# A change to a kernel

A Trainium2 kernel in Tile. Each change is traced through the code before it is run; then its result is given, and at the end why.

## The inputs

From the reference program:

~~~python
D_MODEL = 1024
BATCH = 1
SEQ = 256
DEPTH = 4
CTX_LEN = 256
GRID_W = 64
N_MIXERS = 3
WIDTH = D_MODEL
POOL_WINDOWS = (2, 4, 8, 16)
N_POOL_GROUPS = 4
POOL_GROUP = WIDTH // N_POOL_GROUPS
HEAD_DIM = 64
N_HEADS = WIDTH // HEAD_DIM
WIN_ROWS_MAX = 8
WIN_COLS = 16
CONV_WIDTH = 3
EPS = 1e-6
N_POOL_LAYERS = (DEPTH + 2) // 3
N_NA_LAYERS = (DEPTH + 1) // 3
N_CONV_LAYERS = DEPTH // 3
DEPTH_2 = 2
CHUNK = 64
D_HEAD = 64
QBLOCK = 128
ROPE_THETA = 10000.0
A_HEADS = 4
A_DV = 2 * D_HEAD
B_HEADS = 8
B_LOOKBACK = 8
B_BAND = (B_LOOKBACK + 1) * CHUNK
B_MAX_REL = 256
B_REL_SIZE = CHUNK + B_MAX_REL
C_HEADS = 4
C_DV = 2 * D_HEAD
N_BRANCH = 3
D_FF = 2816
A_QK = A_HEADS * 2 * D_HEAD
A_V = A_HEADS * A_DV
B_QKV = B_HEADS * D_HEAD
C_QK = C_HEADS * D_HEAD
C_V = C_HEADS * C_DV
SPLITS = (A_QK, A_QK, A_V, B_QKV, B_QKV, B_QKV, C_QK, C_QK, C_V, C_V, N_BRANCH * D_MODEL)
IN_COLS = sum(SPLITS)
_drawn_inputs = setup_inputs
def setup_inputs(seed=0):
    out = dict(first_inputs(seed))
    for name, value in second_inputs(seed + 1).items():
        if name != "x":
            out[name + "_2"] = value
    return out
def setup_inputs(seed=0):
    import zlib
    import numpy as np
    out = dict(_drawn_inputs(seed))
    spreads = {}
    factors = {'norm_g': 2.746,
     'na_rpb': 8.0,
     'conv_db': 8.0,
     'ffn1_norm_2': 3.905,
     'a_q_norm_2': 7.157,
     'a_k_norm_2': 6.998,
     'a_lambda_k1_2': 3.426,
     'a_subln_2': 13.165,
     'b_q_norm_2': 8.0,
     'b_k_norm_2': 8.0,
     'c_out_norm_2': 6.845,
     'ffn2_norm_2': 3.981,
     'b_rel_bias_2': 3.465}
    for name, (base, spread) in spreads.items():
        noise = np.random.default_rng([zlib.crc32(name.encode()), seed]).standard_normal(out[name].shape)
        drawn = base * np.exp(spread * noise) if base else spread * noise
        out[name] = __import__('jax').numpy.asarray(drawn.astype(out[name].dtype))
    for name, factor in factors.items():
        out[name] = (out[name] * factor).astype(out[name].dtype)
    return out
~~~

## The kernel

This version passes the check below. Parts that the changes do not touch are left out, as marked.

~~~python
import math
from contextlib import ExitStack
import numpy as np
import concourse.bass as bass
import concourse.tile as tile
from concourse import mybir
from concourse._compat import with_exitstack
F32 = mybir.dt.float32
F32R = mybir.dt.float32r
I32 = mybir.dt.int32
AF = mybir.ActivationFunctionType
ALU = mybir.AluOpType
AX = mybir.AxisListType
PSUM = bass.MemoryType.PSUM
P = 128
D = 1024
S = 256
KD = D // P
DEPTH = 4
DFF = 2816
KF = DFF // P
EPS = 1e-6
NEG = -1.0e30
HEAD = 64
CALL_LATE = 1
ADA_LATE = 7.0
LATE_A = 9.0
# ... lines 28 to 33 stand in the diff
MIX_A = 8.0
N_MM = 4
N_SC = 2
N_MS = 2
BK_N2 = 2
BK_N3 = 0
ST0 = 1
ST1 = 1
ST2 = 3
ST3 = 3
ST4 = 5
# ... lines 45 to 50 stand in the diff
H3 = 0.6
G1 = 3.0
G2 = 6.0
G3 = 0.4
BK_A2 = 0
BK_A3 = 2
# ... lines 57 to 74 left out
RAW_BUFS = 5
W_BUFS = 6
AHEAD = 5
def _consts():
# ... lines 79 to 92 left out
    for p in range(P):
        lo = min(max(63 - p % 64 - 8, 0), 48)
        nm[p, lo:lo + 16] = 0.0
# ... lines 96 to 113 left out
class _Unit:
    __slots__ = ("kind", "ap", "a", "b", "fn", "raw", "hi", "lo", "done")
    def __init__(self, kind, ap, a, b, fn=None):
        self.kind, self.ap, self.a, self.b, self.fn = kind, ap, a, b, fn
        self.raw = self.hi = self.lo = None
        self.done = False
@with_exitstack
def kernel_body(ctx: ExitStack, tc: tile.TileContext, I, csmall, cdec, out, stop=None):
    nc = tc.nc
    V, A, G, T = nc.vector, nc.scalar, nc.gpsimd, nc.tensor
    ctx.enter_context(tc.manual_schedule())
    per = ctx.enter_context(tc.tile_pool(name="per", bufs=1))
    wp = ctx.enter_context(tc.tile_pool(name="wp", bufs=1))
    sm = ctx.enter_context(tc.tile_pool(name="sm", bufs=2))
    psp = ctx.enter_context(tc.tile_pool(name="psp", bufs=1, space=PSUM))
    def mmb():
        return psp.tile([P, 512], F32, tag="mm", bufs=int(N_MM), name="mm")
# ... lines 131 to 136 left out
    units = []
    pos = {"emit": 0, "use": 0, "base": 0, "limit": None, "hold": None}
    def pump_dma():
        while pos["base"] < len(units) and units[pos["base"]].done:
            pos["base"] += 1
        n = 0
        i = pos["base"]
        while i < len(units) and n < RAW_BUFS:
            u = units[i]
            if u.kind != "call" and not u.done:
                n += 1
                if u.raw is None:
                    u.raw = wp.tile([P, u.a, u.b], F32, tag="raw", bufs=RAW_BUFS, name="raw")
                    nc.sync.dma_start(out=u.raw, in_=u.ap)
            i += 1
    def emit_next():
        u = units[pos["emit"]]
        pos["emit"] += 1
        if u.kind == "w":
            u.hi = wp.tile([P, u.a, u.b], F32R, tag="whi", bufs=W_BUFS, name="whi")
            u.lo = wp.tile([P, u.a, u.b], F32R, tag="wlo", bufs=W_BUFS, name="wlo")
# ... lines 158 to 165 left out
    def emit_to(i):
        while pos["emit"] < min(i, len(units)):
            emit_next()
# ... lines 169 to 180 left out
    def get():
        while units[pos["use"]].kind != "w":
            pos["use"] += 1
        fill()
        u = units[pos["use"]]
        pos["use"] += 1
        return u
# ... lines 188 to 216 left out
    def later(us, fn):
        clock["n"] += 1
        pend.append((clock["now"] + us, clock["n"], fn))
        pend.sort(key=lambda x: x[:2])
    def flush():
        while pend:
            pend.pop(0)[2]()
    def tick(us):
        clock["now"] += us
        while pend and pend[0][0] <= clock["now"]:
            pend.pop(0)[2]()
        for x in list(side):
            x.due += us * x.rate
            while x.due >= 1.0 and x.live:
                x.due -= 1.0
                x.step()
    def mm(o, lhsT, rhs, start, stop):
        T.matmul(o, lhsT=lhsT, rhs=rhs, start=start, stop=stop, skip_group_check=True)
    def mm3(o, lh, ll, rh, rl, start, stop):
        mm(o, lh, rh, start, False)
        mm(o, lh, rl, False, False)
        mm(o, ll, rh, False, stop)
    def halves(b):
        return [b[:, 0:256], b[:, 256:512]]
    def fm_unit(outs, u, kk, nk, rh, rl, n, fresh=None, k0=0):
        for m in range(2):
            c = slice(m * P, (m + 1) * P)
            for k in range(u.a):
                mm3(outs[m], u.hi[:, k, c], u.lo[:, k, c], rh(kk + k), rl(kk + k),
                    kk + k == k0 and (n != 256 or m == 0 if fresh is None else fresh), kk + k == (k0 - 1) % nk)
            tick(u.a * 0.327 * n / 256)
# ... lines 248 to 263 left out
        outs = two_outs(n)
# ... lines 265 to 270 left out
    def pair_units(W):
        us = w_cols(W, D, range(0, D, 256))
        return [us[4 * p + q] for p in range(2) for q in (0, 2, 1, 3)]
    def fm_pair(rh, rl):
        outs = [two_outs(256), two_outs(256)]
# ... lines 276 to 279 left out
    def tm_unit(banks, u, kk, xh, xl, tts):
        for tt in tts:
# ... lines 282 to 287 left out
            tick(u.a * 0.327)
    def tm_chunk(xh, xl, ntt):
        banks = [mmb() for _ in range(ntt // 2)]
        kk = 0
        while kk < KD:
            u = get()
# ... lines 294 to 296 left out
    def split(hi, lo, src):
        A.copy(hi, src)
        V.tensor_tensor(lo, src, hi.bitcast(F32), op=ALU.subtract)
# ... lines 300 to 309 left out
    HH = per.tile([P, KD, 516], F32R, name="HH")
    HL = per.tile([P, KD, 516], F32R, name="HL")
# ... lines 312 to 315 left out
    YH, YL = HH[:, :, 260:516], HL[:, :, 260:516]
    xr = xc[:, :, 0:256]
    PR = {}
    rows2 = []
    nrow2 = 0
    for nm, n in (("pool_scale", 16), ("conv_dw", 24), ("conv_db", 8), ("final_g", 8),
                  ("ffn1_norm_2", 16), ("mix_norm_2", 16), ("ffn2_norm_2", 16),
                  ("a_subln_2", 2), ("c_out_norm_2", 8)):
        rows2.append((nm, nrow2, n))
        PR[nm] = par2[:, nrow2:nrow2 + n]
        nrow2 += n
    for nm in ("b_q_norm_2", "b_k_norm_2"):
        PR[nm] = par2[:, nrow2:nrow2 + 2]
        nrow2 += 2
    PR["norm_g"] = par1[:, 0:32]
    adab = par1[:, 32:128].rearrange("p (l f) -> p l f", l=DEPTH)
# ... lines 332 to 337 left out
    def rsqrt(dst, src, mul, n):
        a = sm.tile([P, 32], F32, tag="rs_a", name="rs_a")[:, 0:n]
        t = sm.tile([P, 32], F32, tag="rs_t", name="rs_t")[:, 0:n]
        V.tensor_scalar(a, src, -mul / 4.5, -EPS / 4.5, op0=ALU.mult, op1=ALU.add)
# ... lines 342 to 349 left out
    def acc_sq(pool, tags, j, src, n, scale=None):
        if j == 0:
            sums[tags[0]] = pool.tile([P, 2, n], F32, tag=tags[0], name=tags[0])
            dst = sums[tags[0]]
        else:
            dst = pool.tile([P, 2, n], F32, tag=tags[1], name=tags[1])
        if scale is None:
            A.activation(dst, src, AF.Square)
        else:
            for m in range(2):
                A.activation(dst[:, m, :], src[:, m, :], AF.Square, scale=scale[:, m:m + 1])
        if j:
            V.tensor_tensor(sums[tags[0]], sums[tags[0]], dst, op=ALU.add)
    sums = {}
    def sum_cols(pool, tag, n):
        acc = sums.pop(tag)
        s1 = pool.tile([P, n], F32, tag="accs", name="accs")
        V.tensor_tensor(s1, acc[:, 0, :], acc[:, 1, :], op=ALU.add)
        b = msb()
        for tt in range(n // P):
            mm(b[:, tt:tt + 1], s1[:, tt * P:(tt + 1) * P], ones[:, 0:1], tt == 0, True)
# ... lines 371 to 376 left out
    def spread(n, dst, dg):
        b = msb()
        mm(b[:, 0:n], ones, dg.rearrange("p t q -> p (t q)"), True, True)
        A.copy(dst[:, 0:n], b[:, 0:n])
    def norm_cols(pool, n, tag="acc"):
        ss = sum_cols(pool, tag, n)
        rsqrt(rcol[:, 0:n // P], ss, 1.0 / D, n // P)
    def silu2(pool, dst, ps, n):
        th = pool.tile([P, n], F32, tag="th", bufs=2, name="th")
        A.activation(th, ps, AF.Tanh, scale=0.5)
        V.scalar_tensor_tensor(dst, th, 1.0, ps, op0=ALU.add, op1=ALU.mult)
    fb = ctx.enter_context(ExitStack())
    ap_ = fb.enter_context(tc.tile_pool(name="ada", bufs=1))
    cst_c = ap_.tile([P, KD, 32], F32, name="cst_c")
# ... lines 391 to 418 stand in the diff
            turn()
            cols()
        else:
            for us, fn in zip(when, (rows_, turn, cols)):
                later(us, fn)
    def ada_ap(i, k, blk):
# ... lines 425 to 444 stand in the diff
        for k in range(KD):
            def fn(raw, k=k):
                if k == 0:
                    hold["b"] = scb()
                for q in range(2):
                    j = 2 * (k % 2) + q
                    mm(hold["b"][32 * j:32 * j + 32, :], cst_c[:, k, :], raw[:, 0, q * 512:q * 512 + 512],
                       k < 2, k >= KD - 2)
            res.append(_Unit("fn", ada_ap(i, k, blk), 1, D, fn))
        res.append(_Unit("call", None, 0, 0, lambda: ada_cols(
            i, hold["b"], P, [(2, 8 * blk + 4 * j, (32 * j, 64 + 32 * j)) for j in range(2)])))
        return res
    open_ = []
    def ada_dve(i, blk):
        res, hold = [], {}
        for k in range(KD):
            def fn(raw, k=k):
                cc = csil[:, k:k + 1]
                if k == 0:
                    while len(open_) > 1:
                        open_[0]()
                    hold["a"] = ap_.tile([P, D], F32, tag="ada_acc", bufs=2, name="ada_acc")
                    V.tensor_scalar(hold["a"], raw[:, 0, :], cc, None, op0=ALU.mult)
                else:
                    V.scalar_tensor_tensor(hold["a"], raw[:, 0, :], cc, hold["a"], op0=ALU.mult, op1=ALU.add)
                if k == KD - 1:
                    open_.append(sums_)
            res.append(_Unit("fn", ada_ap(i, k, blk), 1, D, fn))
        def sums_():
# ... lines 474 to 477 left out
            for j in range(2):
                mm(b[32 * j:32 * j + 32, :], sel, hold["a"][:, 512 * j:512 * j + 512], True, True)
            ada_cols(i, b, 64, [(1, 8 * blk + 4 * j, (32 * j,)) for j in range(2)])
        res.append(_Unit("call", None, 0, 0, lambda: later(ADA_LATE, sums_)))
        return res
    def w_units(W, rows, c0, cb=256, kmax=4):
        res = []
        for k0 in range(0, rows // P, kmax):
            a = min(kmax, rows // P - k0)
            ap = W[k0 * P:(k0 + a) * P, c0:c0 + cb].rearrange("(k p) n -> p k n", p=P)
            res.append(_Unit("w", ap, a, cb))
        return res
    def w_cols(W, rows, cols):
        return [u for c in cols for u in w_units(W, rows, c)]
    def mixed(main, extra, weights=None):
        if weights is None:
            weights = [1] * len(main)
        res, e, late, t = [], 0, [], 0.0
        for q, u in enumerate(main):
            res.append(u)
            t += weights[q]
            late = [(n - 1, x) for n, x in late]
            while late and late[0][0] <= 0:
                res.append(late.pop(0)[1])
            while e < int(t / sum(weights) * len(extra) + 1e-6):
                if extra[e].kind == "call":
                    late.append((CALL_LATE, extra[e]))
                else:
                    res.append(extra[e])
                e += 1
        return res + [x for _, x in late]
    def pool_units(j, flat):
        cols = range(0, 2048, 256) if flat else [c + 256 * g for g in (3, 2, 1, 0) for c in (0, 1024)]
        grp = [_Unit("w", I["pool_w_grp"][j, 2 * g:2 * g + 2].rearrange("g (k p) n -> p (g k) n", p=P), 4, 256)
               for g in range(2)]
        wo = I["pool_w_out"][j]
# ... lines 514 to 526 stand in the diff
    na = [u for j in range(4) for c in (1024, 2048, 0) for u in w_units(nw, D, c + 256 * j)]
    na += w_cols(nw, D, range(3072, 4096, 256)) + pair_units(I["na_w_out"][0])
    weights = [2, 2, 2, 2, 1, 1] * 4 + [W_GATE] * 8 + [W_OUT] * 8
    units += na[:int(NA_PLAIN)] + mixed(na[int(NA_PLAIN):], ada_dve(1, 2) + [u for blk in range(3) for u in ada_dve(2, blk)]
                            + ada_dve(3, 0) + ada_dve(3, 1), weights[int(NA_PLAIN):])
    cw = I["conv_w_in"][0]
    cv = w_cols(cw, D, [c + 256 * j for j in range(4) for c in (1024, 2048, 3072, 0)])
    units += mixed(cv + pair_units(I["conv_w_out"][0]), [])
    pin, grp, pout = pool_units(1, False)
    units += pin[:10] + grp[1:] + pin[10:] + [pout[1], pout[3]] + grp[:1] + [pout[q] for q in (5, 7, 0, 2, 4, 6)]
    def ffn_units(nm, l):
        res = []
        for j in range(DFF // 256):
            res += w_units(I[nm + "_w_gate_2"][l], D, 256 * j) + w_units(I[nm + "_w_up_2"][l], D, 256 * j)
        return res + w_cols(I[nm + "_w_down_2"][l], DFF, range(0, D, 256))
    def mix_units(l):
        w = I["w_in_2"][l]
        res = w_cols(w, D, (0, 1024, 512, 1280, 256, 2560, 768, 2816, 1536, 2048, 1792, 2304, 4096, 4352,
                            3072, 3328, 3584, 3840))
        for i in range(3):
            wb = I["w_branch_" + "abc"[i] + "_2"][l]
            for j in range(4):
                res += w_units(w, D, 4608 + 1024 * i + 256 * j) + w_units(wb, 512, 256 * j)
        return res + w_cols(I["w_out_2"][l], D, range(0, D, 256))
    for l in range(2):
        units += ffn_units("ffn1", l) + mix_units(l) + ffn_units("ffn2", l)
# ... lines 553 to 567 left out
    with tc.tile_pool(name="start", bufs=1) as sp:
        G.memset(ones, 1.0)
        G.memset(cst_c, 0.0)
# ... lines 571 to 573 left out
        A.dma_start(out=crow[0:8, :], in_=I["c"].rearrange("a (k p) -> (a k) p", p=P))
        A.dma_start(out=crow[8:16, :], in_=I["c_ctx"].rearrange("(k p) -> k p", p=P))
        nc.sync.dma_start(out=cst, in_=csmall)
        xt = sp.tile([P, 4, D], F32, name="xt")
        nc.sync.dma_start(out=xt[:, 0:2, :], in_=I["x"][0].rearrange("(t p) f -> p t f", p=P))
        nc.sync.dma_start(out=xt[:, 2:4, :], in_=I["ctx"][0].rearrange("(t p) f -> p t f", p=P))
        r1 = sp.tile([P, P], F32, name="r1")
        r2 = ap_.tile([P, P], F32, name="r2")
        A.dma_start(out=r1[0:32, :], in_=flat_rows(I["norm_g"]))
        A.dma_start(out=r1[32:128, :], in_=flat_rows(I["ada_b"]))
        for nm, r0, n in rows2:
            G.dma_start(out=r2[r0:r0 + n, :], in_=flat_rows(I[nm]))
        r0 = rows2[-1][1] + rows2[-1][2]
        for nm in ("b_q_norm_2", "b_k_norm_2"):
            for hh in range(2):
                G.dma_start(out=r2[r0:r0 + 2, hh * 64:hh * 64 + 64], in_=I[nm])
# ... lines 590 to 596 left out
        A.activation(th, cr, AF.Tanh, scale=0.5)
        V.scalar_tensor_tensor(th, th, 1.0, cr, op0=ALU.add, op1=ALU.mult)
        V.tensor_scalar(csil, th, 0.5, None, op0=ALU.mult)
        V.tensor_copy(cst_c[:, :, 0], csil[:, 0:8])
        V.tensor_copy(cst_c[:, :, 1], csil[:, 8:16])
        ss = sp.tile([P, 4], F32, name="ss")
        junk = sp.tile([P, D], F32, name="junk")
        for tt in range(4):
            A.activation(junk, xt[:, tt, :], AF.Square, accum_out=ss[:, tt:tt + 1])
        for m in range(KD):
            b = mmb()
            for tt in range(4):
                T.transpose(b[:, tt * P:(tt + 1) * P], xt[:, tt, m * P:(m + 1) * P], ident)
            V.tensor_copy(xc[:, m, :], b)
        rsqrt(rcol, ss, 1.0 / D, 4)
        dg = diag(sp, 512, rcol)
        emit_to(3)
        spread(512, rb, dg)
        emit_to(6)
# ... lines 616 to 624 stand in the diff
            if m < KD:
                V.tensor_tensor(xs[:, m, :], xs[:, m, :], rb[:, sl], op=ALU.mult)
                A.activation(HH[:, m, sl], xs[:, m, :], AF.Identity, bias=mods[i][:, s, m:m + 1])
            if m:
                q = m - 1
                V.scalar_tensor_tensor(HL[:, q, sl], xs[:, q, :], mods[i][:, s, q:q + 1],
                                       HH[:, q, sl].bitcast(F32), op0=ALU.add, op1=ALU.subtract)
        for m in range(KD + 1):
            later(us + gap * m, lambda m=m: step(m))
    def h_start(m, pool):
        u = pool.tile([P, 1024], F32, tag="y", bufs=2, name="y")
        for s in range(2):
            sl = slice(256 * s, 256 * s + 256)
            t = U[:, m, s, 8:264]
            g, sh = mods[0][:, s, 8 + m:9 + m], mods[0][:, s, m:m + 1]
            G.tensor_scalar(u[:, sl], t, g, sh, op0=ALU.mult, op1=ALU.add)
            A.activation(HH[:, m, sl], t, AF.Identity, scale=g, bias=sh)
        V.tensor_tensor(HL[:, m, 0:512], u[:, 0:512], HH[:, m, 0:512].bitcast(F32), op=ALU.subtract)
    def residual(i, j, outs, n, s0=0):
        m_ = mods[i]
        for m in range(2):
            ft = 2 * j + m
            for s in range(s0, s0 + n // 256):
                sl = slice(s * 256, s * 256 + 256)
                V.scalar_tensor_tensor(xc[:, ft, sl], outs[m][:, sl], m_[:, s, 16 + ft:17 + ft], xc[:, ft, sl],
                                       op0=ALU.mult, op1=ALU.add)
    def hx(n):
        return lambda k: HH[:, k, 0:n]
    def hl(n):
        return lambda k: HL[:, k, 0:n]
    def pool_scale05(pp, j):
        sc05 = pp.tile([P, KD], F32, name="sc05")
        V.tensor_scalar(sc05, PR["pool_scale"][:, 8 * j:8 * j + 8], 0.5, None, op0=ALU.mult)
# ... lines 658 to 661 left out
    def pool_means(pp, U, g, ns):
        up = U[:, 2 * g:2 * g + 2]
        E = V if ns == 2 else G
        cur = pp.tile([P, 2, ns, 272], F32, tag="sa", name="sa")
        E.tensor_tensor(cur[:, :, :, 1:272], up[:, :, :, 0:271], up[:, :, :, 1:272], op=ALU.add)
        lo_, hi_ = 1, 272
        for lev in range(g):
            d = 1 << lev
            tg = "sb" if lev % 2 == 0 else "sa"
            nxt = pp.tile([P, 2, ns, 272], F32, tag=tg, name=tg)
# ... lines 672 to 675 left out
        for m in range(2):
            for e0, c0 in ((0, 8), (8, 256)):
                E.tensor_tensor(cur[:, m, :, c0:c0 + 8], cur[:, m, :, c0:c0 + 8],
                                edge[:, g:g + 1, e0:e0 + 8].to_broadcast([P, ns, 8]), op=ALU.mult)
# ... lines 680 to 685 left out
    def pool_groups(pp, n, z, sc05, SG, OH, OL, order, bank=None):
        rest = None
        for at, g in enumerate(order):
            if at % 2 == 0:
                u = get()
            outs = two_outs(n) if bank is None else halves(bank())
            k0 = 2 * (g % 2)
            for m in range(2):
                c = slice(m * P, (m + 1) * P)
                for k in range(2):
                    zh, zl = z(2 * g + k)
                    mm3(outs[m], u.hi[:, k0 + k, c], u.lo[:, k0 + k, c], zh, zl, k == 0 and (n == 512 or m == 0), k == 1)
            y = pp.tile([P, 2, n], F32, tag="y", bufs=2, name="y")
            for m in range(2):
                ft = 2 * g + m
                V.scalar_tensor_tensor(y[:, m, :], outs[m], sc05[:, ft:ft + 1], SG[:, ft, :], op0=ALU.mult, op1=ALU.mult)
                A.copy(OH[:, ft, 0:n], y[:, m, :])
            if rest is not None:
                rest()
            def rest(g=g, y=y):
                o = slice(2 * g, 2 * g + 2)
                V.tensor_tensor(OL[:, o, 0:n], y, OH[:, o, 0:n].bitcast(F32), op=ALU.subtract)
        rest()
    def norm_half(s, pool):
        b = msb()
        for q in range(2):
            c0 = 256 * s + q * P
            mm(b[:, q:q + 1], rb[:, c0:c0 + P], ones[:, 0:1], q == 0, True)
        rsqrt(rcol[:, 2 * s:2 * s + 2], b[:, 0:2], 1.0 / D, 2)
# ... lines 715 to 719 left out
    def spread_half(s):
        b = msb()
        mm(b[:, 0:256], ones, halfdg[s], True, True)
        A.copy(rb[:, 256 * s:256 * s + 256], b[:, 0:256])
    halfdg = {}
    with tc.tile_pool(name="l0", bufs=1) as pp:
        SG = pp.tile([P, KD, 512], F32, name="SG")
        ZH = pp.tile([P, 4, 512], F32R, name="ZH")
        ZL = pp.tile([P, 4, 512], F32R, name="ZL")
        zs = {}
        pool_edges(U)
        def means(g, outs):
            for m in range(2):
                A.copy(U[:, 2 * g + m, :, 8:264], outs[m].rearrange("p (s t) -> p s t", s=2))
            pool_means(pp, U, g, 2)
            pool_less(U, g)
        def pooled(g):
            for m in range(2):
# ... lines 738 to 765 stand in the diff
            A.copy(par2[:, 0:nrow2], b[:, 0:nrow2])
# ... lines 767 to 778 stand in the diff
        for g in range(4):
            outs = fm_chunk(KD, hx(512), hl(512), 512)
            for m in range(2):
                silu2(pp, SG[:, 2 * g + m, :], outs[m], 512)
            if g < 2:
                pooled(g)
        pooled(2)
        pooled(3)
        pool_groups(pp, 512, lambda ft: zs[ft], sc05_[0], SG, HH, HL, (0, 1, 2, 3))
        sums_ = None
        for jj in range(2):
            outs = fm_chunk(KD, hx(512), hl(512), 512)
            residual(0, jj, outs, 512)
            acc_sq(pp, ("sa", "sb"), jj, xc[:, 2 * jj:2 * jj + 2, :], 512)
        acc = sums.pop("sa")
        us = get_held(4)
        both = [two_outs(512), two_outs(512)]
        for s in (1, 0):
            sl = slice(256 * s, 256 * s + 256)
            for jj in range(2, 4):
                outs = both[jj - 2]
                for q in range(2):
                    fm_unit([o[:, sl] for o in outs], us[2 * jj - 4 + q], 4 * q, KD, lambda k: HH[:, k, sl],
                            lambda k: HL[:, k, sl], 256, s == 1)
                    if s == 0:
                        let_go()
                def update(s=s, jj=jj, outs=outs, sl=sl):
                    residual(0, jj, outs, 256, s)
                    sq = pp.tile([P, 2, 256], F32, tag="sb", name="sb")
                    A.activation(sq, xc[:, 2 * jj:2 * jj + 2, sl], AF.Square)
                    V.tensor_tensor(acc[:, :, sl], acc[:, :, sl], sq, op=ALU.add)
                if s == 0 and jj == 2:
                    later(UPD_LATE, update)
                else:
                    update()
            V.tensor_tensor(rb[:, sl], acc[:, 0, sl], acc[:, 1, sl], op=ALU.add)
            if s == 1:
                flush()
                for m in range(KD):
                    G.tensor_scalar(xc[:, m, sl], xc[:, m, sl], mods[1][:, 1, 8 + m:9 + m], None, op0=ALU.mult)
                later(H1, lambda: norm_half(1, pp))
                later(H2, lambda: spread_half(1))
                make_h(1, 1, xc[:, :, sl], H2 + .3, H3)
        flush()
    l0x.close()
    if stop == 0:
        with tc.tile_pool(name="dbg", bufs=1) as dbg:
# ... lines 826 to 828 left out
    with tc.tile_pool(name="l1", bufs=1) as np_:
        kT = np_.tile([P, KD, 512], F32, name="kT")
        qT = np_.tile([P, KD, 256], F32, name="qT")
        vv = np_.tile([P, 4, D], F32, name="vv")
        oT = xc[:, :, 256:512]
        rpb = I["na_rpb"]
        ready, done = [0], [0]
        def na_bias(h):
            t = np_.tile([P, 640], F32, tag="nb", bufs=2, name="nb")
            tv = t[:, 0:384].rearrange("p (i c) -> p i c", c=64)
            for half in range(2):
                off = rpb.offset + (h * 15 + 5 - half) * 31 + 15 - 63
                src = bass.AP(rpb.tensor, off, [[1, 64], [31, 6], [1, 64]])
                G.dma_start(out=tv[64 * half:64 * half + 64], in_=src)
            G.memset(t[:, 384:640], 0.0)
            G.tensor_tensor(tv, tv, namask.unsqueeze(1).to_broadcast([P, 6, 64]), op=ALU.add)
            return t
        def na_gen():
# ... lines 847 to 849 left out
            def s1(n):
# ... lines 851 to 853 left out
                mm(sc, qT[pb:pb + 64, ft, t * P:(t + 1) * P], kT[pb:pb + 64, ft, :], True, True)
# ... lines 855 to 860 left out
                V.tensor_tensor_reduce(out=L.rearrange(two, a=2), in0=sc.rearrange(two, a=2), in1=bz,
                                       scale=-1.0, scalar=3.0e38, op0=ALU.add, op1=ALU.min, accum_out=mx[:, 0:1])
                A.activation(L, L, AF.Exp, scale=-1.0, bias=mx[:, 0:1], accum_out=mx[:, 1:2])
# ... lines 864 to 872 left out
            def s2(n):
# ... lines 874 to 880 left out
                A.copy(wt[h][:, :, t * P:(t + 1) * P], b.rearrange("p (k q) -> p k q", k=4))
# ... lines 882 to 905 left out
        for j in range(4):
            xh, xl = lambda k, tt: HH[:, k, tt * P:(tt + 1) * P], lambda k, tt: HL[:, k, tt * P:(tt + 1) * P]
            if j == 0:
# ... lines 909 to 911 left out
                us = get_held(4)
# ... lines 913 to 963 left out
    nrm = ctx.enter_context(tc.tile_pool(name="nrm", bufs=1, side="right"))
    dgs = {}
    def norm_a():
        norm_cols(nrm, 256)
        dgs["t"] = diag(nrm, 256, rcol)
    def norm_b():
# ... lines 970 to 984 left out
    def to_next(i):
        def tail(jj):
            operand(jj, mods[i][:, 0, 8:16])
            acc_sq(nrm, ("acc", "sq"), jj, xr[:, 2 * jj:2 * jj + 2, :], 256)
        return tail
    def in_chunks(n, step, between=None):
        later(IN_A, norm_a)
        later(IN_B, norm_b)
        first = None
        for q in range(n):
            outs = fm_chunk(KD, hx(258), hl(258), 258)
# ... lines 996 to 998 left out
            if q == 1:
                flush()
                step(0, first)
            step(q, outs)
            if between is not None and q in between:
                between[q]()
    def normed(pool, outs):
        t = pool.tile([P, 2, 256], F32, tag="nt", bufs=3, name="nt")
        col = sm.tile([P, 2], F32, tag="ncol", bufs=4, name="ncol")
        for m in range(2):
            A.copy(col[:, m:m + 1], outs[m][:, 256:257])
# ... lines 1010 to 1013 left out
    if stop == 1:
        with tc.tile_pool(name="dbg", bufs=1) as dbg:
# ... lines 1016 to 1018 left out
    with tc.tile_pool(name="l2", bufs=1) as cp:
        dw = PR["conv_dw"].rearrange("p (w f) -> p w f", w=3)
        kept = {}
        def conv_step(n, outs):
# ... lines 1023 to 1028 left out
            elif q == 1:
# ... lines 1030 to 1033 left out
                for m in range(2):
# ... lines 1035 to 1037 left out
                    A.activation(cv[:, m, :], zp[:, m, 1:257], AF.Identity, scale=dw[:, 1, ft:ft + 1],
                                 bias=PR["conv_db"][:, ft:ft + 1])
# ... lines 1040 to 1043 left out
            elif q == 2:
# ... lines 1045 to 1048 left out
                A.activation(sg, t, AF.Tanh, scale=0.5)
# ... lines 1050 to 1058 left out
        flush()
        shift_cols(3)
        layer_out(2, to_next(3))
    if stop == 2:
        with tc.tile_pool(name="dbg", bufs=1) as dbg:
# ... lines 1064 to 1068 left out
    fnp = fnx.enter_context(tc.tile_pool(name="fnp", bufs=1, side="right"))
    fg = PR["final_g"]
    gmul = nrm.tile([P, KD], F32, tag="gmul", name="gmul")
    V.tensor_tensor(gmul, fg, PR["ffn1_norm_2"][:, 0:8], op=ALU.mult)
    with tc.tile_pool(name="l3", bufs=1) as pp:
        sc05 = pool_scale05(pp, 1)
        U = pp.tile([P, KD, 1, 272], F32, name="U")
        SG = pp.tile([P, KD, 256], F32, name="SG")
        OH, OL = pp.tile([P, KD, 256], F32R, name="OH"), pp.tile([P, KD, 256], F32R, name="OL")
        pool_edges(U)
        def pool_step(q, outs):
            g = 3 - q // 2
            t, col = normed(pp, outs)
            if q % 2 == 0:
                for m in range(2):
                    A.activation(U[:, 2 * g + m, 0, 8:264], t[:, m, :], AF.Identity, bias=col[m])
                pool_means(pp, U, g, 1)
                def rest():
                    if rests.pop(g, None):
# ... lines 1088 to 1094 stand in the diff
                sg = SG[:, 2 * g:2 * g + 2, :]
                A.activation(sg, t, AF.Tanh, scale=0.5)
                V.scalar_tensor_tensor(sg, sg, 1.0, t, op0=ALU.add, op1=ALU.mult)
        rests = {}
        def groups(order, bank):
            for g in order:
                rests.get(g, int)()
            pool_groups(pp, 256, lambda ft: (YH[:, ft, :], YL[:, ft, :]), sc05, SG, OH, OL, order, bank)
        def out_half(c, k0):
            fm_unit(outs[c], get(), k0, KD, lambda k: OH[:, k, :], lambda k: OL[:, k, :], 256, None, 4)
        in_chunks(8, pool_step, {4: lambda: groups((3, 2), msb)})
        outs = [two_outs(256) for _ in range(4)]
        out_half(0, 4)
        out_half(1, 4)
        groups((1, 0), msb)
        out_half(2, 4)
        out_half(3, 4)
        for jj in range(4):
            out_half(jj, 0)
# ... lines 1114 to 1121 stand in the diff
        rsqrt(rcol[:, 0:2], ss, 1.0 / D, 2)
        a = fnp.tile([P, 2], F32, tag="fn_a", name="fn_a")
        r1c = rcol[:, 0:2]
        V.tensor_tensor(a, ss2, r1c, op=ALU.mult)
        V.tensor_tensor(a, a, r1c, op=ALU.mult)
        r2c = fnp.tile([P, 2], F32, tag="r2c", name="r2c")
        rsqrt(r2c, a, 1.0 / D, 2)
        V.tensor_tensor(r2c, r2c, r1c, op=ALU.mult)
        dgs["t"] = diag(nrm, 256, r2c)
        dgs["f"] = diag(fnp, 256, rcol)
    def final_norm_b():
        spread(256, rb, dgs["t"])
        rb1 = fnp.tile([P, 256], F32, tag="rb1", name="rb1")
        spread(256, rb1, dgs["f"])
        def rest():
            for m in range(KD):
# ... lines 1138 to 1144 stand in the diff
            for j in range(4):
                out_tile(j, dbg)
        return
    rbb = rb[:, 0:256].unsqueeze(1).to_broadcast([P, 2, 256])
    def residual2(j, gnext, pool):
        if gnext is None:
            later(OUT_LATE, lambda: out_tile(j, pool))
# ... lines 1152 to 1158 stand in the diff
            def up(j, gb, ub):
                t1 = fp.tile([P, 2, 256], F32, tag="t1", bufs=2, name="t1")
                V.tensor_tensor(t1, gb, rbb, op=ALU.mult)
                th = fp.tile([P, 2, 256], F32, tag="th", bufs=2, name="th")
                A.activation(th, t1, AF.Tanh, scale=0.5)
                V.scalar_tensor_tensor(t1, th, 1.0, t1, op0=ALU.add, op1=ALU.mult)
                V.tensor_tensor(t1, ub, t1, op=ALU.mult)
                split(UH[:, 2 * j:2 * j + 2, :], UL[:, 2 * j:2 * j + 2, :], t1)
            first = []
# ... lines 1168 to 1173 stand in the diff
                    up(*first)
                ub = fm_bank(KD, hx(256), hl(256))
                if j:
                    up(j, gb, ub)
                else:
                    first = (j, gb, ub)
            for j in range(4):
                b = fm_bank(KF, lambda k: UH[:, k, :], lambda k: UL[:, k, :])
                y = fp.tile([P, 2, 256], F32, tag="t1", bufs=2, name="t1")
                V.scalar_tensor_tensor(y, b, 0.25, rbb, op0=ALU.mult, op1=ALU.mult)
                xj = xr[:, 2 * j:2 * j + 2, :]
                V.tensor_tensor(xj, xj, y, op=ALU.add)
                residual2(j, gnext, fp)
            flush()
    def tables(l):
        def tabt(tag, shape):
            return tabp.tile(shape, F32, tag=tag, name=tag)
        gn = tabt("gn", [P, 2, HEAD])
        tabs = tabt("tabs", [P, 2, 2, 2, HEAD])
        for q, nm in enumerate(("a_q_norm_2", "a_k_norm_2")):
            G.dma_start(out=gn[:, q, :], in_=I[nm][l:l + 1, :].to_broadcast([P, HEAD]))
            g1 = gn[:, q:q + 1, :].to_broadcast([P, 2, HEAD])
            V.tensor_tensor(tabs[:, q, 0], c2, g1, op=ALU.mult)
            V.tensor_tensor(tabs[:, q, 1, :, 0:32], s2[:, :, 0:32], g1[:, :, 32:64], op=ALU.mult)
            V.tensor_tensor(tabs[:, q, 1, :, 32:64], s2[:, :, 32:64], g1[:, :, 0:32], op=ALU.mult)
        lam_init = 0.8 - 0.6 * math.exp(-0.3 * l)
        lv = tabt("lv", [P, 4, HEAD])
        for q, nm in enumerate(("a_lambda_q1_2", "a_lambda_k1_2", "a_lambda_q2_2", "a_lambda_k2_2")):
            G.dma_start(out=lv[:, q, :], in_=I[nm][l:l + 1, :].to_broadcast([P, HEAD]))
        le = tabt("le", [P, 2])
        nlam = tabt("nlam", [P, 1])
        lj = tabt("lj", [P, HEAD])
        for q in range(2):
            V.tensor_tensor_reduce(out=lj, in0=lv[:, 2 * q, :], in1=lv[:, 2 * q + 1, :], scale=1.0, scalar=0.0,
                                   op0=ALU.mult, op1=ALU.add, accum_out=le[:, q:q + 1])
        A.activation(le, le, AF.Exp)
        V.tensor_tensor(nlam, le[:, 1:2], le[:, 0:1], op=ALU.subtract)
        V.tensor_scalar(nlam, nlam, -lam_init, None, op0=ALU.add)
        gcol = tabt("gcol", [P, 8])
        V.tensor_scalar(gcol[:, 0:1], PR["a_subln_2"][:, l:l + 1], 1.0 - lam_init, None, op0=ALU.mult)
        V.scalar_tensor_tensor(gcol[:, 1:2], PR["b_q_norm_2"][:, l:l + 1], 0.125, PR["b_k_norm_2"][:, l:l + 1],
                               op0=ALU.mult, op1=ALU.mult)
        V.tensor_scalar(gcol[:, 4:8], PR["c_out_norm_2"][:, 4 * l:4 * l + 4], 0.5, None, op0=ALU.mult)
        return tabs, nlam, gcol
    def mix(l, tabs, nlam, gcol, gnext):
        with tc.tile_pool(name="mix", bufs=1) as xp:
# ... lines 1220 to 1224 left out
            rel = I["b_rel_bias_2"]
# ... lines 1226 to 1233 left out
            def project():
                banks = tm_chunk(lambda k, tt: HH[:, k, tt * P:(tt + 1) * P],
                                 lambda k, tt: HL[:, k, tt * P:(tt + 1) * P], 2)
                return banks[0].rearrange("p (t f) -> p t f", t=2)
            def scaled(dst, ps, col):
                for tt in range(2):
                    A.activation(dst[:, tt, :], ps[:, tt, :], AF.Copy, scale=col[:, tt:tt + 1])
            def head_norm(zs, muls):
                ss = scratch("h_ss", [P, 2, 8], 2)
                r = scratch("h_r", [P, 2, 8], 2)
                for q, z in enumerate(zs):
                    sq = scratch("ra", [P, 2, 256], 2)
                    A.activation(sq, z, AF.Square)
                    V.tensor_reduce(out=ss[:, q, :], in_=sq.rearrange("p t (h d) -> p (t h) d", d=HEAD), axis=AX.X,
                                    op=ALU.add)
                rsqrt(r.rearrange("p q h -> p (q h)"), ss.rearrange("p q h -> p (q h)"), 1.0 / HEAD, 16)
                for q, z in enumerate(zs):
                    zv = z.rearrange("p t (h d) -> p (t h) d", d=HEAD)
                    rq = r[:, q, :].unsqueeze(2).to_broadcast([P, 8, HEAD])
# ... lines 1253 to 1255 left out
            def rotate(z, C, Sn):
# ... lines 1257 to 1264 left out
                V.tensor_tensor(zv, zv, C.unsqueeze(2).to_broadcast([P, 2, 4, HEAD]), op=ALU.mult)
                V.tensor_tensor(z, z, ra, op=ALU.add)
            turned = [0]
            def to_features(z, dst, scale=None, late=LATE_C):
                def go():
# ... lines 1270 to 1274 left out
                    if scale is None:
# ... lines 1276 to 1452 left out
            def c_gen(qk, v, scg):
# ... lines 1454 to 1466 left out
                def s3(h):
                    L = L_.pop(h)
                    b = (msb, scb, mmb)[int(BK_C3)]()
                    d = slice(h * P, (h + 1) * P)
                    mm(b[:, 0:P], L[:, 0:P], v[:, 0, d], True, True)
                    mm(b[:, P:2 * P], L[:, P:2 * P], v[:, 0, d], True, False)
                    mm(b[:, P:2 * P], L[:, 2 * P:3 * P], v[:, 1, d], False, True)
# ... lines 1474 to 1501 left out
            later(MIX_A, norm_a)
            def first_v():
                ps = project()
                flush()
# ... lines 1506 to 1517 left out
            for j in range(2):
                b = fm_bank(KD, hx(256), hl(256))
# ... lines 1520 to 1522 left out
                A.activation(th, t1, AF.Tanh, scale=0.5)
# ... lines 1524 to 1538 left out
            for i in range(3):
# ... lines 1540 to 1545 left out
                for j in range(4):
                    b = fm_bank(KD, hx(256), hl(256))
                    tg = scratch("z", [P, 2, 256], 4)
                    V.tensor_tensor(tg, b, rbb, op=ALU.mult)
                    A.activation(tg, tg, AF.Tanh, scale=0.5)
# ... lines 1551 to 1560 left out
                            split(YH[:, o:o + 2, :], YL[:, o:o + 2, :], mg[:, 2 * q:2 * q + 2, :])
            for j in range(4):
                b = fm_bank(KD, lambda k: YH[:, (k + 4) % 8, :], lambda k: YL[:, (k + 4) % 8, :])
                xj = xr[:, 2 * j:2 * j + 2, :]
                V.scalar_tensor_tensor(xj, b, 0.5, xj, op0=ALU.mult, op1=ALU.add)
                residual2(j, gnext, xp)
# ... lines 1567 to 1574 stand in the diff
                    out_tile(j, dbg)
            return
        mix(l, *tb, gain("ffn2_norm_2", l))
        if stop == 5 + 3 * l:
            with tc.tile_pool(name="dbg", bufs=1) as dbg:
                for j in range(4):
                    out_tile(j, dbg)
            return
        ffn(norm_a, norm_b, gain("ffn1_norm_2", 1) if l == 0 else None)
        if stop == 6 + 3 * l and l == 0:
            with tc.tile_pool(name="dbg", bufs=1) as dbg:
# ... lines 1586 to 1588 left out
_INS = [
    "x", "c", "ctx", "c_ctx", "norm_g", "ada_w", "ada_b", "pool_w_in", "pool_w_grp", "pool_scale",
    "pool_w_out", "na_w_in", "na_rpb", "na_w_out", "conv_w_in", "conv_dw", "conv_db", "conv_w_out",
    "final_g", "ffn1_norm_2", "ffn1_w_gate_2", "ffn1_w_up_2", "ffn1_w_down_2", "mix_norm_2", "w_in_2",
# ... lines 1593 to 1597 left out
def kernel(**inputs):
# ... lines 1599 to 1601 left out
    arrays, I = {}, {}
    consts = _consts()
    for name, a in [(n, inputs[n]) for n in _INS] + list(consts.items()):
# ... lines 1605 to 1607 left out
        I[name] = ap
    out = nc.dram_tensor("out_0_dram", (1, S, D), F32, kind="ExternalOutput").ap()
    with tile.TileContext(nc) as tc:
        kernel_body(tc, I, I["small"], I["dec"], out)
    r = _run(nc, [arrays], core_ids=[0])
    return r.results[0]["out_0_dram"]
~~~

## The check

Each version is built for the chip and then run in the instruction-level simulator with its race detector on. The run must end, and the outputs must be finite and agree with the reference within bounds. A version can fail by a data race, a semaphore race, a deadlock, NaN or inf, wrong values, a read of memory that it has not written, or a refusal by the build. The simulator fills memory that was never written with NaN and refuses most reads of bytes that still belong to an earlier tile. Tile gives a tile its slot at its first write; tiles of one tag take their slots in the order in which the code first writes them, while other ready work may be reordered; a deadlock over slots is found when the kernel is built.

## Change 1, to the kernel above

~~~diff
--- before.py
+++ after.py
@@ -28,6 +28,9 @@
 LATE_B = 9.0
 LATE_C = 9.0
 LATE_K = 2.0
+QT1 = 0.6
+QT2 = 0.7
+ACC_LATE = 6.0
 WAIT_B = 1
 IN_A = 7.0
 IN_B = 9.5
@@ -45,6 +48,7 @@
 ST5 = 5
 ST6 = 11
 REST = 3.0
+REST_K = 1.6
 NA_PLAIN = 7
 H1 = 2.5
 H2 = 5.5
@@ -391,28 +395,28 @@
     sel = ap_.tile([P, 32], F32, name="sel")
     csil = ap_.tile([P, 16], F32, name="csil")
     mods = {}
-    def ada_cols(i, b, n, items, when=(0.5, 4.5, 5.5)):
+    def ada_cols(i, b, n, items, when=(0.5, 4.5, 5.5), nt=4):
         if i not in mods:
             mods[i] = ap_.tile([P, 2, 24], F32, tag="mods", bufs=4, name="mods")
         m = mods[i]
         row = ap_.tile([P, 512], F32, tag="adarow", name="adarow")
         hold = {}
         def rows_():
-            A.copy(row[0:n, :], b[0:n, :])
+            A.copy(row[0:n, 0:nt * P], b[0:n, 0:nt * P])
         def turn():
             hold["t"] = msb().rearrange("p (s q) -> p s q", q=P)
-            for s in range(4):
+            for s in range(nt):
                 T.transpose(hold["t"][:, s, 0:n], row[0:n, s * P:(s + 1) * P], ident[0:n, 0:n])
         def cols():
             tv = hold["t"]
             for nr, f, rows in items:
-                mv = m[:, 0:nr, f:f + 4]
-                add = adab[:, i, f:f + 4].unsqueeze(1).to_broadcast([P, nr, 4])
+                mv = m[:, 0:nr, f:f + nt]
+                add = adab[:, i, f:f + nt].unsqueeze(1).to_broadcast([P, nr, nt])
                 for q in rows:
-                    V.tensor_tensor(mv, tv[:, :, q:q + nr].rearrange("p s r -> p r s"), add, op=ALU.add)
+                    V.tensor_tensor(mv, tv[:, 0:nt, q:q + nr].rearrange("p s r -> p r s"), add, op=ALU.add)
                     add = mv
                 if 8 <= f < 16:
-                    g = PR["norm_g"][:, 8 * i + f - 8:8 * i + f - 4].unsqueeze(1).to_broadcast([P, nr, 4])
+                    g = PR["norm_g"][:, 8 * i + f - 8:8 * i + f - 8 + nt].unsqueeze(1).to_broadcast([P, nr, nt])
                     V.scalar_tensor_tensor(mv, mv, 1.0, g, op0=ALU.add, op1=ALU.mult)
         if when is None:
             rows_()
@@ -425,20 +429,20 @@
         return I["ada_w"][i][k * P:(k + 1) * P, blk * D:(blk + 1) * D].rearrange("(a p) n -> p a n", a=1)
     def ada_start(h):
         res, hold = [], {}
-        for k in range(0, KD, 2):
+        for k in range(0, KD, 4):
             for blk in range(2):
                 def fn(raw, k=k, blk=blk):
                     if k == 0 and blk == 0:
                         hold["b"] = scb()
-                    for q in range(2):
-                        mm(hold["b"][32 * blk:32 * blk + 32, :], cst_c[:, k + q, :], raw[:, q, :],
+                    for q in range(4):
+                        mm(hold["b"][32 * blk:32 * blk + 32, 0:256], cst_c[:, k + q, :], raw[:, q, :],
                            k + q == 0, k + q == KD - 1)
-                c0 = blk * D + 512 * h
-                res.append(_Unit("fn", I["ada_w"][0][k * P:(k + 2) * P, c0:c0 + 512].rearrange("(a p) n -> p a n", p=P),
-                                 2, 512, fn))
+                c0 = blk * D + 256 * h
+                res.append(_Unit("fn", I["ada_w"][0][k * P:(k + 4) * P, c0:c0 + 256].rearrange("(a p) n -> p a n", p=P),
+                                 4, 256, fn))
         res.append(_Unit("call", None, 0, 0, lambda: ada_cols(
-            0, hold["b"], 64, [(2, 8 * blk + 4 * h, (32 * blk,)) for blk in range(2)],
-            (0.0, 1.2, 2.0) if h else None)))
+            0, hold["b"], 64, [(2, 8 * blk + 2 * h, (32 * blk,)) for blk in range(2)],
+            (0.0, QT1, QT2) if h else None, 2)))
         return res
     def ada_pe(i, blk):
         res, hold = [], {}
@@ -514,13 +518,14 @@
         return w_cols(I["pool_w_in"][j], D, cols), grp, w_cols(wo, D, range(0, D, 256))
     pin, grp, pout = pool_units(0, True)
     pout = grp + pout
-    a0 = ada_start(0)
-    n_half = len(a0)
-    units += a0 + [pin[0], pin[2]]
-    n_main = len(units)
-    a1 = ada_start(1)
-    units += a1[:6] + [pin[1], pin[3]] + a1[6:]
-    n_start = len(units)
+    units += ada_start(0)
+    n_first = len(units)
+    units += [pin[0], pin[2]]
+    n_quarter = []
+    for h in range(1, 4):
+        units += ada_start(h)
+        n_quarter.append(len(units))
+        units += [pin[1], pin[3]] if h == 2 else []
     units += pin[4:10] + mixed(pin[10:], ada_pe(0, 2) + ada_pe(1, 0) + ada_dve(3, 2))
     units += mixed(pout, ada_pe(1, 1))
     nw = I["na_w_in"][0]
@@ -616,9 +621,9 @@
         b = msb()
         T.transpose(b[:, 0:128], r1, ident)
         A.copy(par1, b[:, 0:128])
-        for m in range(4):
+        for m in range(2):
             normed_start(m)
-        emit_to(n_half)
+        emit_to(n_first)
     def make_h(i, s, xs, us, gap=0.75):
         sl = slice(256 * s, 256 * s + 256)
         def step(m):
@@ -738,28 +743,33 @@
                 ft = 2 * g + m
                 zs[ft] = (ZH[:, ft, :], ZL[:, ft, :]) if g < 2 else (HH[:, ft, 0:512], HL[:, ft, 0:512])
                 split(*(z.rearrange("p (s t) -> p s t", s=2) for z in zs[ft]), U[:, ft, :, 8:264])
-        for m in range(4):
+        for m in range(2):
             h_start(m, pp)
-            emit_to(min(n_half + m + 1, n_main))
-        for m in range(4, KD):
+            emit_to(n_first + m + 1)
+        for m in range(2, KD):
             normed_start(m)
-        pos["limit"] = n_main
         both = [two_outs(512), two_outs(512)]
-        firsts = []
-        for q in range(2):
-            firsts.append(get())
-        emit_to(n_main + int(ST0))
-        steps = iter([int(x) for x in (ST1, ST2, ST3, ST4, ST5, ST6)])
-        for k in range(4):
+        def start_unit(q, k):
+            u = us[2 * (k // 4) + q]
+            for m in range(2):
+                c = slice(m * P, (m + 1) * P)
+                mm3(both[q][m], u.hi[:, k % 4, c], u.lo[:, k % 4, c], HH[:, k, 0:512], HL[:, k, 0:512], k == 0, k == KD - 1)
+                tick(0.654)
+        pos["limit"] = n_first + 2
+        us = [get(), get()]
+        for h in range(3):
             for q in range(2):
-                u = firsts[q]
-                for m in range(2):
-                    c = slice(m * P, (m + 1) * P)
-                    mm3(both[q][m], u.hi[:, k, c], u.lo[:, k, c], HH[:, k, 0:512], HL[:, k, 0:512], k == 0, False)
-                tick(2 * 0.654)
-                emit_to(n_main + next(steps, 11))
+                start_unit(q, 2 * h)
+            emit_to(n_quarter[h])
+            for q in range(2):
+                start_unit(q, 2 * h + 1)
+            flush()
+            if h == 1:
+                pos["limit"] = n_quarter[1] + 2
+                us += [get(), get()]
+            for m in range(2):
+                h_start(2 * h + 2 + m, pp)
         pos["limit"] = None
-        flush()
         def params():
             b = msb()
             T.transpose(b[:, 0:nrow2], r2[0:nrow2, :], ident[0:nrow2, 0:nrow2])
@@ -767,12 +777,11 @@
             sc05_.append(pool_scale05(pp, 0))
         sc05_ = []
         later(15.0, params)
-        for m in range(4, KD):
-            h_start(m, pp)
         for g in range(4):
             if g < 2:
                 outs = both[g]
-                fm_unit(outs, get(), 4, KD, hx(512), hl(512), 512)
+                for k in range(KD - 2, KD):
+                    start_unit(g, k)
             else:
                 outs = fm_chunk(KD, hx(512), hl(512), 512)
             means(g, outs)
@@ -1088,7 +1097,7 @@
                         pool_less(U, g)
                         split(YH[:, 2 * g:2 * g + 2, :], YL[:, 2 * g:2 * g + 2, :], U[:, 2 * g:2 * g + 2, 0, 8:264])
                 rests[g] = rest
-                later(REST + 1.6 * g, rest)
+                later(REST + REST_K * g, rest)
             else:
                 for m in range(2):
                     A.activation(t[:, m, :], t[:, m, :], AF.Identity, bias=col[m])
@@ -1114,8 +1123,10 @@
             residual(3, jj, outs[jj], 256)
             src = xr[:, 2 * jj:2 * jj + 2, :]
             operand(jj, gmul)
-            acc_sq(nrm, ("acc", "sq"), jj, src, 256)
-            acc_sq(fnp, ("acc2", "sq"), jj, src, 256, scale=fg[:, 2 * jj:2 * jj + 2])
+            def squares(jj=jj, src=src):
+                acc_sq(nrm, ("acc", "sq"), jj, src, 256)
+                acc_sq(fnp, ("acc2", "sq"), jj, src, 256, scale=fg[:, 2 * jj:2 * jj + 2])
+            later(ACC_LATE, squares)
     def final_norm_a():
         ss = sum_cols(nrm, "acc", 256)
         ss2 = sum_cols(fnp, "acc2", 256)
@@ -1138,7 +1149,6 @@
                 V.scalar_tensor_tensor(xr[:, m, :], xr[:, m, :], fg[:, m:m + 1], rb1, op0=ALU.mult, op1=ALU.mult)
             fnx.close()
         later(10.0, rest)
-    flush()
     fb.close()
     if stop == 3:
         with tc.tile_pool(name="dbg", bufs=1) as dbg:
@@ -1152,7 +1162,7 @@
         else:
             operand(j, gnext)
             acc_sq(nrm, ("acc", "sq"), j, xr[:, 2 * j:2 * j + 2, :], 256)
-    def ffn(na_, nb_, gnext):
+    def ffn(na_, nb_, gnext, beside_=None):
         with tc.tile_pool(name="ffn", bufs=1) as fp:
             UH = fp.tile([P, KF, 256], F32R, name="UH")
             UL = fp.tile([P, KF, 256], F32R, name="UL")
@@ -1168,6 +1178,8 @@
             later(FF_LATE, na_)
             for j in range(KF // 2):
                 gb = fm_bank(KD, hx(256), hl(256))
+                if j == 4 and beside_ is not None:
+                    beside_()
                 if j == 1:
                     flush()
                     nb_()
@@ -1567,8 +1579,9 @@
     def gain(nm, l):
         return PR[nm][:, 8 * l:8 * l + 8]
     for l in range(2):
-        tb = tables(l)
-        ffn(*((final_norm_a, final_norm_b) if l == 0 else (norm_a, norm_b)), gain("mix_norm_2", l))
+        tb = []
+        ffn(*((final_norm_a, final_norm_b) if l == 0 else (norm_a, norm_b)), gain("mix_norm_2", l),
+            lambda: tb.extend(tables(l)))
         if stop == 4 + 3 * l:
             with tc.tile_pool(name="dbg", bufs=1) as dbg:
                 for j in range(4):
~~~

### Trace

1. The diff, hunk by hunk.
- Constants: `QT1`, `QT2`, `ACC_LATE`, `REST_K` are new.
- `ada_cols` gains `nt=4`. It narrows the `adarow` copy, the transposes, the `mods` columns, and the `adab` and `norm_g` slices to `nt`.
- `ada_start(h)`: k steps by 4, raw units are [P,4,256], the scb bank uses columns 0:256, and the quarter writes mods columns `8*blk+2*h` with nt=2.
- Unit list: `n_first`, `n_quarter`; four quarters, with `pin[0], pin[2]` after the first and `pin[1], pin[3]` after the third.
- Start block: `normed_start` runs for 2 tiles, then `emit_to(n_first)`.
- Layer 0: `start_unit` replaces the old loop; `h_start` is spread over three trips, and the four mm banks in `both` are filled k by k.
- Pool group loop: for g<2 it runs k=6,7 from `us`.
- `REST_K` takes the place of 1.6.
- Squares of layer 3 go through `later(ACC_LATE, squares)`, and a `flush()` before `fb.close()` goes away.
- `ffn` gains `beside_`, and `tables(l)` runs inside it at j=4.

2. Unit indices by hand. `ada_start(0)` has k in (0,4) and blk in (0,1), so four "fn" units 0..3 and one call at index 4; `n_first` = 5. `pin[0], pin[2]` are 5 and 6. Quarter 1 is 7..11, so `n_quarter[0]` = 12. Quarter 2 is 12..16, `n_quarter[1]` = 17. `pin[1], pin[3]` are 17 and 18. Quarter 3 is 19..23, `n_quarter[2]` = 24. Before the change, `ada_start(0)` had k in (0,2,4,6), eight units and the call at index 8, with `n_half` = 9.

3. Raw shapes and the accumulation. A raw unit is 4*256 = 1024 floats per partition, as 2*512 was. The access `W[k*P:(k+4)*P, c0:c0+256]` rearranged to `p a n` gives [128,4,256]. The matmuls for blk 0 and blk 1 write partitions 0:32 and 32:64 of one bank. The PSUM page of the Trainium skill says that a first matmul clears the written bits per bank and 32-partition quadrant, so the two groups are independent. `k + q == 0` opens each and 7 ends each. This closes.

4. The width nt=2 in `ada_cols`. `row[0:n, 0:256]` is copied and `T.transpose` reads s=0,1 from it. `cols` reads `tv[:, 0:2, q:q+nr]`, which is written. f is 2h or 8+2h, so `8 <= f < 16` still sorts shift from gain (8,10,12,14), and `norm_g` is sliced at `f-8 : f-6`. Three blocks of other callers keep nt=4. The shapes agree.

5. When does the call of quarter 0 run? It passes `None` for `when` because h is 0, so the `when is None` branch runs rows, turn and cols at once, at the point where unit 4 is emitted. `cols` reads `adab[:, i, f:f+nt]` and `PR["norm_g"]`. By `PR["norm_g"] = par1[:, 0:32]` and `adab = par1[:, 32:128]`, both are bytes of `par1`.

6. Who writes `par1`, and when? In the start block the printed order is `dg = diag(...)`, `emit_to(3)`, `spread(512, rb, dg)`, `emit_to(6)`, and then, from the hunk, `b = msb()`, `T.transpose(b[:, 0:128], r1, ident)`, `A.copy(par1, b[:, 0:128])`. The two `emit_to` lines are not in the diff, so they stand with 3 and 6.
- `emit_to(i)` runs `emit_next()` while `pos["emit"] < min(i, len(units))`.
- `emit_to(3)` emits 0, 1, 2.
- `emit_to(6)` emits 3, 4, 5. Index 4 is now the call of quarter 0.
- Formerly units 3, 4, 5 were all "fn", and the call at 8 came with `emit_to(n_half)` after the copy.

So `cols` of quarter 0 is traced before `A.copy(par1, ...)`. Its `V.tensor_tensor(mv, tv..., add)` reads `par1[:, 32:34]` for i=0, f=0, and the gain line reads `par1[:, 0:2]`.

7. Can anything order the copy first? Tile takes dependencies from the order in which code is traced, and the schedule here is `tc.manual_schedule()`. A read traced ahead of the only printed write gets no edge from that write; rather, the later write waits for the read. `par1` is filled over its 128 columns by that single copy. The definition of `par1` and lines 571 to 573 and 590 to 596 are left out, so an earlier fill cannot be excluded from print. A full write by transposed `r1` leaves no reason for one, and a zero fill would still give mods without bias and gain. The body of `emit_next` for a call (lines 158 to 165) is also left out; the call's `fn` being invoked there is what the list is built for. The fault follows: VectorE reads never-written bytes of `par1`.

8. The remaining places. `start_unit`: `us[2*(k//4)+q]` gives pin0/pin2 for k<4 and pin1/pin3 for k>=4, matching column blocks 0 and 256. `HH[:, k]` for k=0,1 comes from `h_start(0..1)`. Trip h=0 ends in `h_start(2),(3)`, needing mods columns 2,3 and 10,11 from quarter 1, emitted by `emit_to(12)` and finished by `flush()`. Trip h=1 uses k=2,3, emits to 17, and gets units 17 and 18 under limit 19. Trip h=2 uses k=4,5 and quarter 3, then `h_start(6),(7)`. For g=0,1, k=6,7 end the groups. Each index is written before it is read.

9. Weight slots: `whi` has 6. pin0, pin2, pin1, pin3 take four; pin4 and on are emitted at g=2, when all reads of the first four have been issued. No cycle shows.

10. Squares: jj is bound by default argument, and pend keeps time order, so the j=0 creation of `sums` precedes the adds. With the `flush()` gone, `final_norm_a` is scheduled by `later(FF_LATE, na_)`; FF_LATE is left out, but j==1 flushes in queue order. Whether it sorts behind the last squares cannot be settled from print. `tables` at j=4 fills `tb` before `mix(l, *tb, ...)`.

11. Weighing. The certain fault is the one of steps 6 and 7: with the call at index 4 and `emit_to(6)` ahead of the `par1` copy, the first quarter's shift and gain are made from unwritten memory on every schedule. It comes in the start block, before anything else in doubt. The forecast is a refusal for reading never-written memory; NaN downstream would be the second form of the same fault.

Verdict before the run: it reads memory that it has not written, or goes out of bounds (chance of passing: 6 in 100).

### Result

The version read memory that it had not written, or went out of bounds.

~~~text
RuntimeError: Attempt to read data for sbuf tensor par1_74 (id: 11) accessed memory that's uninitialized
~~~

## Trying a fix

Steps 6 and 7 found this fault: the message's uninitialized `par1_74` is the `par1` that `cols` of quarter 0 reads. `emit_to(6)` must stop before the call at index 4; `emit_to(n_first)`, after the copy, already emits it.

~~~diff
--- before.py
+++ after.py
@@ -618,5 +618,5 @@
         emit_to(3)
         spread(512, rb, dg)
-        emit_to(6)
+        emit_to(n_first - 1)
         b = msb()
         T.transpose(b[:, 0:128], r1, ident)
~~~

`n_first` is 5, so the patched line stops after the four matmul units 0 to 3. The call at 4 then follows `A.copy(par1, ...)` and precedes `h_start(0)`, which needs its `mods` columns. No slot or bank is added. A second fault may still be hidden: without the removed `flush()`, the last `squares` must come before `final_norm_a`, and `FF_LATE` is not printed. The index slip is closed, so a pass is likelier than not. Chance of passing: 85 in 100.

The patched version passed the check.

The run confirms the cure under the check, and `FF_LATE`, left open in the forecast, brought no failure; the patched version was not run on a chip. "`emit_to(6)` must stop before the call at index 4" is too narrow: moving the `par1` copy ahead of it would also restore the order. The patch keeps the quarters. The reads of `par1` by the first quarter's call now wait for the copy, as they must, and `pin[0]`, index 5, is no longer emitted before that copy.

## Why change 1 failed

The deciding rule, that bytes be written before they are read, is the check's, and Tile orders accesses as the code writes them, so a read traced ahead of its write gets no edge from it. Before the change the call stood at index 8, and `emit_to(n_half)`, after the copy, ran it. By the code a chip would be harmed: the first quarter's shift and gain columns would be built from stale bytes.

The trace in hindsight. The forecast was right, and step 6 decided it: "Index 4 is now the call of quarter 0", set against the two unmoved `emit_to` lines and the later copy. Step 5 supplied the immediate `None` branch. The counts 5, 12, 17, 24 and the old 9 hold on recount.

Step 4 is false in "Three blocks of other callers keep nt=4": the printed code has two other call sites, in `ada_pe` and `ada_dve`, and they serve ten blocks, three and seven.

Step 7 left open an earlier fill of `par1` in left-out lines; the message settles that the bytes read had none. Step 9 rests on the left-out body of `fill`, and step 10 left the value of `FF_LATE` open. The patched version keeps both pieces of code and passed, so the check found no fault there.

To carry over. When a list of work units is made shorter or regrouped, recount which index each literal `emit_to` bound now reaches, and check that any call unit newly inside the bound reads only bytes that the code writes ahead of those reads.
